# A change to a kernel

A Trainium2 kernel in raw Bass. Each change is traced through the code before it is run; then its result is given, and at the end why.

## The inputs

From the reference program:

~~~python
D_MODEL = 2048
BATCH = 1
SEQ = 512
DEPTH = 1
D_PLE = 256
RMS_EPS = 1e-6
POOL_WINDOWS = (2, 4, 8, 16)
N_POOL_GROUPS = 4
POOL_GROUP_DIM = 128
D_POOL = N_POOL_GROUPS * POOL_GROUP_DIM
N_HEADS = 12
QK_NOPE_DIM = 128
QK_ROPE_DIM = 64
QK_HEAD_DIM = QK_NOPE_DIM + QK_ROPE_DIM
V_HEAD_DIM = 128
Q_LORA_RANK = 512
KV_LORA_RANK = 512
D_ATTN = N_HEADS * V_HEAD_DIM
ROPE_THETA = 10000.0
Q_BLOCK = 128
D_MIX = D_POOL + D_ATTN
D_IN = D_POOL + Q_LORA_RANK + KV_LORA_RANK + QK_ROPE_DIM
PEER_HEADS = 8
PEER_N_KEYS = 128
PEER_N_EXPERTS = PEER_N_KEYS * PEER_N_KEYS
PEER_TOPK = 16
PEER_HALF_DIM = 128
PEER_QUERY_DIM = 2 * PEER_HALF_DIM
PEER_TOKEN_CHUNK = 128
PEER_V_SCALE = 0.5
kernel_name = "hymba_pool_mla_peer_block"
_drawn_inputs = setup_inputs
def setup_inputs(seed: int = 0) -> dict:
    key = jax.random.key(seed)
    ks = jax.random.split(key, 24)
    f32 = jnp.float32
    nrm = lambda k, shape, sc: jax.random.normal(k, shape, f32) * sc
    gain = lambda k, shape: 1.0 + 0.02 * jax.random.normal(k, shape, f32)
    L = DEPTH
    return {
        "x": jax.random.normal(ks[0], (BATCH, SEQ, D_MODEL), f32),
        "p": jax.random.normal(ks[1], (DEPTH, BATCH, SEQ, D_PLE), f32),
        "positions": jnp.broadcast_to(jnp.arange(SEQ, dtype=jnp.int32), (BATCH, SEQ)),
        "mix_norm_g": gain(ks[2], (L, D_MODEL)),
        "w_in": nrm(ks[3], (L, D_MODEL, D_IN), D_MODEL ** -0.5),
        "pool_w": nrm(ks[4], (L, N_POOL_GROUPS, POOL_GROUP_DIM, POOL_GROUP_DIM), POOL_GROUP_DIM ** -0.5),
        "pool_scale": gain(ks[5], (L, D_POOL)),
        "q_norm_g": gain(ks[6], (L, Q_LORA_RANK)),
        "w_uq": nrm(ks[7], (L, Q_LORA_RANK, N_HEADS * QK_HEAD_DIM), Q_LORA_RANK ** -0.5),
        "kv_norm_g": gain(ks[8], (L, KV_LORA_RANK)),
        "w_ukv": nrm(ks[9], (L, KV_LORA_RANK, N_HEADS * (QK_NOPE_DIM + V_HEAD_DIM)), KV_LORA_RANK ** -0.5),
        "w_o": nrm(ks[10], (L, D_MIX, D_MODEL), D_MIX ** -0.5),
        "ffn_norm_g": gain(ks[11], (L, D_MODEL)),
        "peer_wq": nrm(ks[12], (L, D_MODEL, PEER_HEADS * PEER_QUERY_DIM), D_MODEL ** -0.5),
        "peer_sub_keys": nrm(ks[13], (L, PEER_HEADS, 2, PEER_N_KEYS, PEER_HALF_DIM), PEER_HALF_DIM ** -0.5),
        "peer_u": nrm(ks[14], (L, PEER_N_EXPERTS, D_MODEL), D_MODEL ** -0.5),
        "peer_v": nrm(ks[15], (L, PEER_N_EXPERTS, D_MODEL), PEER_V_SCALE),
        "ple_norm_g": gain(ks[16], (L, D_MODEL)),
        "ple_w_gate": nrm(ks[17], (L, D_MODEL, D_MODEL), D_MODEL ** -0.5),
        "ple_w_proj": nrm(ks[18], (L, D_PLE, D_MODEL), D_PLE ** -0.5),
        "final_norm_g": gain(ks[19], (D_MODEL,)),
    }
def setup_inputs(seed=0):
    import zlib
    import numpy as np
    out = dict(_drawn_inputs(seed))
    spreads = {}
    factors = {'pool_scale': 18.488,
     'q_norm_g': 5.738,
     'kv_norm_g': 4.477,
     'ple_norm_g': 64.0,
     'final_norm_g': 8.472,
     'ffn_norm_g': 5.907}
    for name, (base, spread) in spreads.items():
        noise = np.random.default_rng([zlib.crc32(name.encode()), seed]).standard_normal(out[name].shape)
        drawn = base * np.exp(spread * noise) if base else spread * noise
        out[name] = __import__('jax').numpy.asarray(drawn.astype(out[name].dtype))
    for name, factor in factors.items():
        out[name] = (out[name] * factor).astype(out[name].dtype)
    return out
~~~

## The kernel

This version passes the check below. Parts that the changes do not touch are left out, as marked.

~~~python
from contextlib import ExitStack
import concourse.bass as bass
import numpy as np
from concourse import mybir
F32 = mybir.dt.float32
F32R = mybir.dt.float32r
BF16 = mybir.dt.bfloat16
U32 = mybir.dt.uint32
I32 = mybir.dt.int32
ALU = mybir.AluOpType
ACT = mybir.ActivationFunctionType
AX = mybir.AxisListType
P = 128
T = 512
D = 2048
DC = D // P
# ... lines 17 to 19 left out
LC = 512 // P
QK = 192
SCALE = QK ** -0.5
WINDOWS = (2, 4, 8, 16)
PH = 8
# ... lines 25 to 33 stand in the diff
U_HEAD0 = U_IN + N_IN
HEAD_HALF = 6
U_V = U_HEAD0 + 1
# ... lines 37 to 40 left out
GROUP = 4
N_GROUPS = NK // GROUP
# ... lines 43 to 50 left out
N_PEER = PER_GROUP * N_GROUPS
# ... lines 52 to 55 left out
C_IDENT, C_IOTA, C_MASK, C_DUP = 0, 128, 256, 384
C_GAIN = 512
# ... lines 58 to 64 stand in the diff
N_OH = ONE_TB * TB // OH
# ... lines 66 to 72 stand in the diff
                w_o, w_q, keys, u_t, u_rows, v_t, v, w_proj, w_gate, out_t):
# ... lines 74 to 80 stand in the diff
        K = 1024
        raw_whole = at("raw_whole", 0, [P, 16, P])
        raw = [raw_whole[:, 8 * s:8 * s + 8, :] for s in range(2)]
        w_hi = [at(f"w_hi{s}", (8 + 8 * s) * K, [P, 16, P], F32R) for s in range(2)]
        w_lo = [at(f"w_lo{s}", (24 + 8 * s) * K, [P, 16, P], F32R) for s in range(2)]
        h_at, one, two, rest = 40 * K, 72 * K, 136 * K, 200 * K
        h = at("h", h_at, [P, DC, T])
        x1_hi = at("x1_hi", one, [P, DC, T], F32R)
        v_all = at("v_all", one, [P, DC, T])
# ... lines 90 to 97 stand in the diff
        ident_b = at("ident_b", rest + K + 512, [P, P], BF16)
        mask_b = at("mask_b", rest + K + 768, [P, P], BF16)
        gain = at("gain", rest + 2 * K, [P, N_GAIN])
        rope_c = at("rope_c", rest + 2 * K + 320, [P, 3])
        p_inv = at("p_inv", rest + 2 * K + 352, [P, 4, 16])
        neg_max = at("neg_max", rest + 2 * K + 640, [P, TC])
        row_sum = at("row_sum", rest + 2 * K + 672, [P, TC])
        row_inv = at("row_inv", rest + 2 * K + 704, [P, TC])
        rinv = at("rinv", rest + 3 * K, [P, T])
# ... lines 107 to 109 left out
        x_rows = at("x_rows", rest + 7 * K, [P, D])
        zeros = x_rows
        expert = at("expert", rest + 15 * K, [P, PH, TOPK], U32)
        gate_rows = at("gate_rows", rest + 15 * K + 512, [P, ROWS])
        dots = at("dots", rest + 16 * K, [P, ROWS])
        mix = at("mix", rest + 16 * K + 512, [P, ROWS])
        ident_r = at("ident_r", rest + 17 * K, [P, P], F32R)
# ... lines 117 to 128 stand in the diff
        x_acc = [at(f"x_acc{i}", two + (32 + 2 * i) * K, [P, T]) for i in range(4)]
        pos_i = at("pos_i", two + 54 * K, [P, T], I32)
# ... lines 131 to 155 left out
        picked = [at(f"picked{i}", one + (30 + 2 * i) * K, [P, TC * TOPK, TOPK], BF16) for i in range(2)]
        pos_b = at("pos_b", one + 34 * K, [P, 2, TC * TOPK, RUN], BF16)
# ... lines 158 to 165 stand in the diff
        b_pos = at("b_pos", one + 50 * K + 256, [P, TC, TOPK], U32)
        pos_hl = at("pos_hl", one + 51 * K, [P, 2, TC * TOPK], U32)
# ... lines 168 to 171 left out
        hk_ij = at("hk_ij", one, [P, N_OH, 2 * OH, RUN], BF16)
        hk_g = at("hk_g", one + 3584, [P, N_OH, 3 * OH, RUN], BF16)
        hk_gate = at("hk_gate", one + 8960, [P, N_OH * OH])
        one_ij = [at(f"one_ij{i}", one + 9856 + 4 * K * i, [P, 2 * OH, NK // RUN, RUN], BF16) for i in range(2)]
# ... lines 176 to 191 stand in the diff
        stage_b = [at("stage_b0", rest + 5 * K, [P, 4, P]), at("stage_b1", one + 60 * K, [P, 4, P])]
        raw_b_whole = at("raw_b_whole", one + 56 * K - 256, [P, 16, P])
        raw_b = [raw_b_whole[:, 8 * s:8 * s + 8, :] for s in range(2)]
        early_row = [at(f"early_row{i}", (8 + 16 * i) * K, [P, D]) for i in range(2)]
        row = [at(f"row{i}", one + o, [P, D])
               for i, o in enumerate((row_at_one, row_at_one + 8 * K, 40 * K - 256, 48 * K - 256))]
# ... lines 198 to 205 left out
        bank = [ctx.enter_context(nc.psum_tensor(f"bank{i}", [P, T], F32)) for i in range(8)]
        def sem(name):
            return ctx.enter_context(nc.semaphore(name))
# ... lines 209 to 267 left out
        spill_out = sem("spill_out")
# ... lines 269 to 273 left out
        hk_ready = sem("hk_ready")
# ... lines 275 to 282 left out
        e_scaled, e_gelu, e_gated, e_hi, e_ready = (
            sem(f"e_{n}") for n in ("scaled", "gelu", "gated", "hi", "ready"))
# ... lines 285 to 290 stand in the diff
        row_in = [sem(f"row_in{i}") for i in range(4)]
        row_done = sem("row_done")
        dots_gelu, mix_ready = sem("dots_gelu"), sem("mix_ready")
        acc_turned, acc_added = sem("acc_turned"), sem("acc_added")
# ... lines 295 to 306 left out
        def a_slot(m, par):
            return m if m or not par else GROUP
# ... lines 309 to 313 left out
            return tensor[:, bass.ds(n, 1), :].rearrange("p a t -> p (a t)")
        def row_loads(k):
# ... lines 316 to 332 stand in the diff
            return EARLY + sum(group_rows(j) for j in range(g))
        def first_a(g):
            since, k = (0, EARLY) if g < G_DOT else (G_DOT, 0)
            return k + sum(len(a_places(j)) for j in range(since, g))
        def first_b(g):
            return sum(len(b_places(j)) for j in range(0 if g < G_DOT else G_DOT, g))
        assert first_place(G_DOT) == ALL_ROWS and first_place(N_GROUPS - 2) == 2 * ALL_ROWS
        assert first_a(N_GROUPS - 2) == ROWS and first_b(N_GROUPS - 2) == ROWS_B
# ... lines 341 to 353 left out
                return 2
            return slot
# ... lines 356 to 362 stand in the diff
            return (q + 1) * 4 * GATE_UNITS // N_OH
        def begun(i):
# ... lines 365 to 369 left out
        def _(sp):
# ... lines 371 to 384 left out
            sp.dma_start(gain[:, :], gains).then_inc(small_in, 16)
# ... lines 386 to 392 left out
            sp.dma_start(ident[:, :], consts[:, C_IDENT:C_IDENT + P]).then_inc(const_in, 16)
# ... lines 394 to 399 left out
            sp.dma_start(pos_i[:, :], positions.to_broadcast([P, T])).then_inc(const_in, 16)
# ... lines 401 to 412 left out
            for n in range(2, HEADS):
                load_unit(n + U_HEAD, head_w(n))
                if n - 2 < 2 * PUT_TB:
                    b, half = divmod(n - 2, 2)
                    sp.dma_start(g_dram[b, :, 64 * half:64 * half + 64, :],
                                 zeros[:, :].rearrange("p (i t) -> p i t", t=TB)).then_inc(zeros_stored, 16)
# ... lines 419 to 493 left out
        def _(pe):
            def passes(out, blk, slot, m_hi, m_lo, first, last):
                pe.matmul(out, w_hi[slot][:, blk, :], m_hi, start=first, stop=False)
                pe.matmul(out, w_hi[slot][:, blk, :], m_lo, start=False, stop=False)
                return pe.matmul(out, w_lo[slot][:, blk, :], m_hi, start=False, stop=last)
            def half_in(u, s):
                pe.wait_ge(lo_ready, 2 * u + 1 + s)
            def unit(u, slot, out, x_hi, x_lo, before=None, quarter_done=None):
                for b in range(16):
# ... lines 503 to 506 left out
                    mm = passes(out, b, slot, x_hi(b), x_lo(b), b == 0, b == 15)
# ... lines 508 to 537 left out
            def latent_sum(i):
                pe.wait_ge(lat_sq, i + 1)
                pe.wait_ge(stat_var, i + 1)
                for c in range(LC):
                    mm = pe.matmul(bank[7][:, :], ones[:, :], sq_l[:, c, :], start=(c == 0), stop=(c == LC - 1))
# ... lines 543 to 571 left out
            def turn_probs(hd, t):
# ... lines 573 to 578 left out
                for c in range(t + 1):
                    mm = pe.transpose(out[:, c * P:(c + 1) * P], prob[:, t * (t + 1) // 2 + c, :], ident[:, :])
                mm.then_inc(turned, 1)
            def mix_head(hd, par):
# ... lines 583 to 585 left out
                for c in range(TC):
                    mm = pe.matmul(bank[6][:, c * P:T], v_h[par][:, c, :], prob_t[:, c, c * P:T],
# ... lines 588 to 610 left out
            def values(n):
                slot = (U_V + n) % 2
                for t in range(TC):
                    ts = slice(t * P, (t + 1) * P)
# ... lines 615 to 617 left out
                    for c in range(LC):
# ... lines 619 to 624 left out
                        mm = pe.matmul(out, l_lo[1][:, c, ts], hi_c, start=False, stop=(c == LC - 1))
# ... lines 626 to 655 left out
            def key_scores(n, k):
                pe.wait_ge(q_ready, n + 1)
                for t in range(TC):
                    mm = pe.matmul(bank[2 + k][:, t * P:(t + 1) * P], q_f[k][:, t * P:(t + 1) * P],
# ... lines 660 to 684 left out
            def sparse_rows(i):
                if i >= 2:
                    pe.wait_ge(rows_out, i - 1)
                for n in (2 * i, 2 * i + 1):
                    pe.wait_ge(stage_ready, n + 1)
                    for j in range(2):
                        k = 2 * (n - 2 * i) + j
                        mm = pe.transpose(bank[6 + i % 2][:, k * P:(k + 1) * P], stage[n % 4][:, j, :], ident[:, :])
                    mm.then_inc(stage_used, 1)
            def sparse_rows_b(i):
# ... lines 695 to 699 left out
                for j in range(4):
                    mm = pe.transpose(bank[6 + i % 2][:, j * P:(j + 1) * P], stage_b[i % 2][:, j, :], ident[:, :])
# ... lines 702 to 704 left out
            def last_scores(quarter):
                if quarter == 1:
                    pe.wait_ge(s_ready, 2 * PH - 2)
# ... lines 708 to 715 left out
            pe.wait_ge(s_ready, 2 * PH - 1)
            pe.matmul(bank[2][:, 0:2], rinv[:, T - P:T], ident[:, 0:2], start=True, stop=True)
            pe.wait_ge(stage_ready, 9)
            pe.matmul(bank[2][:, 2:4], stage[0][:, 0, :], ident[:, 0:2], start=True, stop=True).then_inc(col_made, 1)
            for e in range(3, 6):
                alone(e)
            pe.wait_ge(topk_step, PER_TOPK * PH)
            pe.wait_ge(s_ready, 2 * PH)
            pe.wait_ge(col_made, 2)
            for i in range(3):
                for t in range(1, TCD):
                    mm = pe.transpose(bank[i][:, t * P:(t + 1) * P],
                                      sel[i][:, t, :, :].rearrange("p h k -> p (h k)"), ident[:, :])
                mm.then_inc(hk_turned, 1)
            for e in range(6, PLAIN):
                alone(e)
            def g_group(q, s, first=False):
                pe.wait_ge(oh_g, q + 1)
                for half in range(2):
                    out = bank[6 + half]
                    if not first:
                        pe.wait_ge(g_out, 2 * q - 1 + half)
                    for t in range(4):
                        o = 4 * half + t
                        for part in range(3):
                            mm = pe.matmul(out[:, t * P:(t + 1) * P],
# ... lines 742 to 744 left out
                    mm.then_inc(g_done, 1)
            def gate_unit(i):
# ... lines 747 to 751 left out
                if i < GATE_UNITS - 1:
                    spill(2 * (PH - 1) + e, e % 2, U_ALONE + e, (U_ALONE + e) % 2, quarter_done=quarter_done)
                else:
                    unit_dense(U_PEER, U_PEER % 2, 0, quarter_done=quarter_done)
            def turn_acc(i):
                if i >= 2:
                    pe.wait_ge(acc_added, i - 1)
                for j in range(4):
                    c = 4 * i + j
# ... lines 761 to 771 stand in the diff
                if scaled is not None:
                    pe.wait_ge(e_scaled, scaled)
                unit_dense(u, slot, b)
            def late_product(g, par, u, slot):
                half_in(u, 0)
                half_in(u, 1)
                for i, m in enumerate((0, 3, 1, 2)):
                    if i == 0:
                        pe.wait_ge(e_ready, GROUP * g + GROUP - 1)
                    elif i == 3:
                        pe.wait_ge(e_ready, GROUP * g + GROUP)
                    for c in range(4):
# ... lines 784 to 790 stand in the diff
                if q == 0:
                    pe.wait_ge(e_ready, GROUP * g + GROUP)
                half_in(u, 0)
                half_in(u, 1)
                for c in range(4):
                    if not (first and q == 0):
# ... lines 797 to 803 stand in the diff
                for k, scaled in enumerate((g * GROUP, g * GROUP + 1, g * GROUP + 3)[:2 if last else 3]):
                    first_product(peer_unit(g, k), peer_slot(k, par), (1 + k + par) % 2,
# ... lines 806 to 831 left out
            for n in range(DC):
# ... lines 833 to 837 left out
                elif 2 <= n < 6:
                    pe.wait_ge(v_added, 16 * N_GROUPS - 5 + n)
                for c in range(2):
                    mm = passes(bank[n % 8][:, :], b + c, u % 2, pt_hi[:, c, :], pt_lo[:, c, :], c == 0, c == 1)
                mm.then_inc(weights_used if n % 8 == 7 else proj_done, 1)
# ... lines 843 to 854 left out
            def column_sums(out, squares):
                for q in range(TC):
                    mm = pe.matmul(out[:, 2 * q:2 * q + 2], squares[:, q * P:(q + 1) * P], ones[:, 0:2],
# ... lines 858 to 869 left out
            for q in range(TC):
                pe.wait_ge(diag_ready, q + 1)
                mm = pe.matmul(bank[5][:, q * P:(q + 1) * P], ones[:, :], diag[:, q, :], start=True, stop=True)
            mm.then_inc(stat_sum, 1)
        @block.scalar
        def _(act):
# ... lines 876 to 981 left out
            for g in range(4):
                act.wait_ge(pool_mixed, g + 1)
                act.activation(x1_hi[:, g, :], bank[2 + g][:, :], ACT.Copy,
                               scale=gain[:, G_POOL - C_GAIN + g:G_POOL - C_GAIN + g + 1]).then_inc(pool_hi, 1)
# ... lines 986 to 994 left out
            def residual_out(n, k):
# ... lines 996 to 998 left out
                act.activation(chunk(x2_hi, n), chunk(h, n), ACT.Copy,
                               scale=gain[:, bass.ds(n + G_FFN - C_GAIN, 1)])\
# ... lines 1001 to 1010 left out
            def score_out(n, k):
                act.wait_ge(s_done, n + 1)
                act.activation(s_f[k][:, :, :].rearrange("p t n -> p (t n)"), bank[2 + k][:, :], ACT.Copy)\
# ... lines 1014 to 1017 left out
            def spill(n, k, u):
                if not isinstance(n, int) or n >= 1:
# ... lines 1020 to 1026 stand in the diff
            std(3, rinv)
            hi(U_WQ + 2, U_WQ % 2)
            score_out(0, 0)
# ... lines 1030 to 1044 left out
            def rows_stage(n):
                if n >= 4:
                    act.wait_ge(stage_used, n - 3)
                for j in range(2):
                    c = 2 * n + j
                    ins = act.activation(stage[n % 4][:, j, :], h[:, c, T - P:T], ACT.Copy,
                                         scale=gain[:, c + G_FFN - C_GAIN:c + G_FFN - C_GAIN + 1])
                ins.then_inc(stage_ready, 1)
            def rows_evict(i):
                act.wait_ge(stage_used, 2 * i + 2)
                act.activation(x_rows[:, 4 * P * i:4 * P * (i + 1)], bank[6 + i % 2][:, :], ACT.Copy).then_inc(rows_out, 1)
# ... lines 1056 to 1058 left out
            for e in range(PLAIN):
# ... lines 1060 to 1064 left out
                if e == 3:
                    act.wait_ge(col_made, 1)
                    act.activation(rinv_col[:, :], bank[2][:, 0:4], ACT.Copy).then_inc(col_made, 1)
                    gates(PH - 1)
                spill(2 * (PH - 1) + e, e % 2, U_ALONE + e)
                if e < 2:
                    rows_evict(2 * e)
                    rows_evict(2 * e + 1)
                if e == 0:
# ... lines 1074 to 1110 stand in the diff
                    act.wait_ge(g_done, 2 * ((TB // OH) * b + q) + half + 1)
                    t0 = OH * q + 4 * half
                    act.activation(g_blk[s][:, :, t0:t0 + 4].rearrange("p i t -> p t i"),
                                   bank[6 + half][:, :].rearrange("p (t i) -> p t i", i=NK), ACT.Copy)\
                       .then_inc(g_out, 1)
            def hi_half(e, half):
                hi(U_ALONE + e, (U_ALONE + e) % 2, halves=(half,))
# ... lines 1118 to 1122 left out
            def gate_set(q):
# ... lines 1124 to 1130 left out
                for i in range(GATE_UNITS):
                    if begun(i) == q:
# ... lines 1133 to 1139 stand in the diff
            def rows_evict_b(i):
                act.wait_ge(stage_b_used, i + 1)
# ... lines 1142 to 1144 left out
                act.activation(x_rows_b[:, 4 * P * i:4 * P * (i + 1)], bank[6 + i % 2][:, :], ACT.Copy).then_inc(rows_out, 1)
            def gelu(j):
                act.wait_ge(e_scaled, j + 1)
                act.activation(h_g[:, :, :], by_blocks(h_s), ACT.Gelu_apprx_tanh).then_inc(e_gelu, 1)
            def gated_hi(j, a):
                act.wait_ge(e_gated, j + 1)
                act.activation(by_blocks(a_hi[a]), h_a[:, :, :], ACT.Copy).then_inc(e_hi, 1)
            def activate(j, a):
                gelu(j)
# ... lines 1154 to 1160 stand in the diff
                    act.wait_ge(acc_step, ACC + c)
                act.activation(sq_h[c % 2][:, :], h[:, c, :], ACT.Square).then_inc(h3_sq, 1)
            def peer_group(g, par, first=False, last=False):
                p = g * GROUP + 1
# ... lines 1165 to 1169 left out
                if first:
# ... lines 1171 to 1174 left out
                    act.wait_ge(g_done, 2 * (TB // OH) * ONE_TB)
# ... lines 1176 to 1255 left out
        def _(dve):
# ... lines 1257 to 1263 left out
            def lo_peer(g, k, par, halves=(0, 1), first=False):
# ... lines 1265 to 1269 left out
                for s in halves:
                    dve.wait_ge(hi_ready, 2 * u + s + 1)
                    dve.tensor_tensor(w_lo[slot][:, 8 * s:8 * s + 8, :], raw_two[x][s][:, :, :],
                                      w_hi[slot][:, 8 * s:8 * s + 8, :].bitcast(F32), ALU.subtract).then_inc(lo_ready, 1)
            def inverse(k, buf, n):
                dve.wait_ge(stat_sum, k + 1)
                dve.tensor_scalar(buf[:, :], bank[7][:, :], 1.0 / n, EPS, ALU.mult, ALU.add).then_inc(stat_var, 1)
# ... lines 1277 to 1280 left out
            for c in range(DC):
# ... lines 1282 to 1284 left out
                dve.scalar_tensor_tensor(x1_lo[:, c, :], h[:, c, :], gain[:, c:c + 1],
                                         x1_hi[:, c, :].bitcast(F32), ALU.mult, ALU.subtract).then_inc(x1_ready, 1)
            lo(1, 1)
            dve.wait_ge(const_in, 16 * 8)
# ... lines 1289 to 1296 stand in the diff
                   .then_inc(x_added, 1)
            def in_evict(u, slot):
                dve.wait_ge(weights_used, u + 1)
                dve.tensor_tensor(chunk(z, u), bank[slot][:, :], rinv[:, :], ALU.mult).then_inc(in_out, 1)
# ... lines 1301 to 1306 left out
            for i in range(1, 4):
                dve.wait_ge(x_added, 3 + i)
                dve.tensor_tensor(x_acc[0][:, :], x_acc[0][:, :], x_acc[i][:, :], ALU.add).then_inc(x_added, 1)
# ... lines 1310 to 1316 left out
            def rope_do(ins):
                rope[0] += 1
                ins.then_inc(rope_step, 1)
# ... lines 1320 to 1337 left out
            def latent(i):
                inverse(i + 1, rinv_l, LC * P)
                for c in range(LC):
                    zc = z[:, 4 * i + c, :]
                    dve.scalar_tensor_tensor(zc, zc, gain[:, G_Q - C_GAIN + 4 * i + c:G_Q - C_GAIN + 4 * i + c + 1],
                                             rinv_l[:, :], ALU.mult, ALU.mult).then_inc(lat_norm, 1)
# ... lines 1344 to 1461 left out
            LOWEST = -3.0e38
            def top16(step, values, index, src, cut, n, mid=lambda: None, late=lambda: None):
                for t in range(TC):
                    ins = dve.max(values[:, t, 0:8], src[:, t, 0:n])
                step(ins, max_next=True)
                for t in range(TC):
                    dve.max_index(index[:, t, 0:8], values[:, t, 0:8], src[:, t, 0:n])
                    ins = dve.match_replace(cut[:, t, 0:n], values[:, t, 0:8], src[:, t, 0:n], LOWEST)
                step(ins, max_next=True)
                mid()
                for t in range(TC):
                    ins = dve.max(values[:, t, 8:16], cut[:, t, 0:n])
                step(ins, max_next=True)
                late()
                for t in range(TC):
                    ins = dve.max_index(index[:, t, 8:16], values[:, t, 8:16], cut[:, t, 0:n])
# ... lines 1478 to 1488 left out
            def keys_and_gates(step, hd, between=lambda: None):
# ... lines 1490 to 1503 left out
                for p in range(2):
                    ins = dve.tensor_tensor(
# ... lines 1506 to 1577 left out
            def row_mix(k, b, loads, before, part_b=False):
# ... lines 1579 to 1585 left out
                dve.scalar_tensor_tensor(to[:, :], row[b][:, :], column(mix_b if part_b else mix, k), to[:, :],
                                         ALU.mult, ALU.add).then_inc(row_done, 1)
# ... lines 1588 to 1591 left out
            def split_gates():
# ... lines 1593 to 1595 left out
                dve.wait_ge(hk_ready, 2)
                for part in range(2):
                    dve.tensor_tensor(gates_left, gates_left, first_of(part), ALU.subtract).then_inc(hk_split, 1)
                    dve.wait_ge(hk_split, 2 * part + 1)
                    dve.tensor_copy(hk_g[:, :, OH * (part + 1):OH * (part + 2), :],
                                    gates_left.unsqueeze(3).to_broadcast([P, N_OH, OH, RUN])).then_inc(hk_split, 1)
                    dve.wait_ge(hk_split, 2 * part + 2)
            def one_hots(q, s):
# ... lines 1604 to 1607 left out
                dve.tensor_tensor(one_ij[s][:, :, :, :], iota_b[:, None, :, :].to_broadcast(both),
                                  hk_ij[:, q, :, :].unsqueeze(2).to_broadcast(both), ALU.is_equal).then_inc(oh_ij, 1)
                dve.wait_ge(oh_ij, q + 1)
                for part in range(3):
                    ins = dve.tensor_tensor(one_g[s][:, OH * part:OH * (part + 1), :, :], one_ij[s][:, 0:OH, :, :],
                                            hk_g[:, q, OH * part:OH * (part + 1), :].unsqueeze(2).to_broadcast(runs),
                                            ALU.mult)
                ins.then_inc(oh_g, 1)
            split_gates()
            dve.wait_ge(hk_ready, 5)
# ... lines 1618 to 1636 left out
            def scale(j, m, par, n, u=None, b=None):
                if m == GROUP - 1:
                    dve.wait_ge(h_in[par], 16 * n + 16)
                    dve.tensor_tensor(by_quarters(h_s), h_pre[par][:, :, :], by_quarters(rinv), ALU.mult)\
# ... lines 1641 to 1647 stand in the diff
                dve.tensor_tensor(h_a[:, :, :], h_g[:, :, :], g_tile[par][:, :, m, :], ALU.mult).then_inc(e_gated, 1)
            def gated_lo(j, m, par):
                a = a_slot(m, par)
                dve.wait_ge(e_hi, j + 1)
                dve.tensor_tensor(by_blocks(a_lo[a]), h_a[:, :, :], by_blocks(a_hi[a]).bitcast(F32), ALU.subtract)\
                   .then_inc(e_ready, 1)
            def add_acc(i):
                dve.wait_ge(acc_turned, i + 1)
                hc = h[:, 4 * i:4 * i + 4, T - P:T]
# ... lines 1657 to 1665 stand in the diff
                    if last and k == 6:
                        lo(U_PROJ, U_PROJ % 2, halves=(s,))
                    elif first and k == 7:
# ... lines 1669 to 1678 left out
                if first:
                    lo_half(1, 0)
                    lo_half(1, 1)
                    dve.wait_ge(g_done, 2 * (TB // OH) * ONE_TB)
# ... lines 1683 to 1713 left out
                def add_v(q, c):
# ... lines 1715 to 1718 left out
                    hc = h[:, 4 * q + c, 0:TD]
                    dve.tensor_tensor(hc, bank[2 + c][:, 0:TD], hc, ALU.add).then_inc(v_added, 1)
                for q in range(4):
# ... lines 1722 to 1738 left out
                        gated_lo(p + 3, 0, 1 - par)
                    elif q == 2:
# ... lines 1741 to 1746 stand in the diff
                    add_v(q, 3)
                    if last:
                        for c in range(2 * q, 2 * q + 2):
                            third_lo(c)
            def third_lo(c):
                dve.wait_ge(x3_hi_ready, c + 1)
                dve.scalar_tensor_tensor(x2_lo[:, c, :], h[:, c, :],
                                         gain[:, G_PLE - C_GAIN + c:G_PLE - C_GAIN + c + 1],
                                         x2_hi[:, c, :].bitcast(F32), ALU.mult, ALU.subtract).then_inc(x3_ready, 1)
# ... lines 1756 to 1775 left out
            def mixes_of(g):
                def mix_a(s):
                    n = first_place(g) + a_places(g)[s]
                    if g == G_DOT and s == 0:
                        dve.wait_ge(dots_gelu, 2)
                        dve.tensor_tensor(mix_b[:, :], mix_b[:, :], gate_rows_b[:, :], ALU.mult)
                        dve.tensor_tensor(mix[:, :], mix[:, :], gate_rows[:, :], ALU.mult).then_inc(mix_ready, 1)
# ... lines 1783 to 1853 left out
        def _(pool):
# ... lines 1855 to 1929 left out
            for k in range(2 * EARLY - 4, TOPK):
                put_gate_of(PH - 1, k)
            pool.wait_ge(row_done, EARLY)
            pool.wait_ge(g_done, 2 * (TB // OH) * ONE_TB)
            pool.wait_ge(g_in[0], 16)
            for k in range(EARLY, EARLY + 2):
# ... lines 1936 to 1942 stand in the diff
            for g in range(G_DOT, N_GROUPS - 2):
                load_group(g, v)
            for c in range(DC):
                pool.wait_ge(h3_sq, c + 1)
                pool.wait_ge(acc_step, ACC + c + 1)
                pool.tensor_tensor(acc[:, :], acc[:, :], sq_h[c % 2][:, :], ALU.add).then_inc(acc_step, 1)
def _units(w, rows, cols):
# ... lines 1950 to 2007 left out
    got = run_bass_kernel_spmd(nc, [{f"in_{n}": v for n, v in arrays.items()}], core_ids=[0])
    return got.results[0]["out_t"].transpose(2, 1, 0).reshape(1, T, D)
~~~

## The check

Each version is built for the chip and then run in the instruction-level simulator with its race detector on. The run must end, and the outputs must be finite and agree with the reference within bounds. A version can fail by a data race, a semaphore race, a deadlock, NaN or inf, wrong values, a read of memory that it has not written, or a refusal by the build. The simulator fills memory that was never written with NaN and refuses most reads of bytes that still belong to an earlier tile.

## Change 1, to the kernel above

~~~diff
--- before.py
+++ after.py
@@ -25,9 +25,11 @@
 TOPK = 16
 NK = 128
 HK = PH * TOPK
-TD = 352
+TD = 342
+TW = 352
 TCD = TD // P + 1
-TK = 32
+TK = 42
+SHARE = 3
 D_PLE = 256
 U_IN = 0
 N_IN = 13
@@ -58,7 +60,7 @@
 G_MIX, G_FFN, G_PLE, G_FIN, G_Q, G_KV, G_POOL = (C_GAIN + o for o in (0, 16, 32, 48, 64, 68, 72))
 N_GAIN = 76
 TB = 32
-N_TB = TD // TB
+N_TB = TW // TB
 PUT_TB = P // TB
 ONE_TB = N_TB - PUT_TB
 OH = 8
@@ -66,7 +68,7 @@
 RUN = 4
 ROWS = HK
 EARLY = 8
-ROWS_B = TK
+ROWS_B = -(-HK // SHARE)
 ALL_ROWS = ROWS + ROWS_B
 G_DOT = 15
 def build_block(nc, x_t, p_t, positions, gains, consts, rope_cols, pool_inv, w_in, pool_w, w_head, w_v,
@@ -74,7 +76,7 @@
     ctx = ExitStack()
     with ctx:
         base = (nc.sbuf_base + 63) // 64 * 64
-        h_dram = nc.dram_tensor("spilled_scores", (N_GROUPS, P, TD), F32, kind="Internal").ap()
+        h_dram = nc.dram_tensor("spilled_scores", (N_GROUPS, P, TW), F32, kind="Internal").ap()
         g_dram = nc.dram_tensor("gate_matrix", (N_TB, P, NK, TB), F32, kind="Internal").ap()
         def at(name, offset, shape, dtype=F32):
             return nc.alloc_sbuf_tensor_at(name, shape, dtype, offset=base + offset)
@@ -90,8 +92,8 @@
         x1_lo = at("x1_lo", one + 32 * K, [P, DC, T], F32R)
         x2_hi = at("x2_hi", two, [P, DC, T], F32R)
         x2_lo = at("x2_lo", two + 32 * K, [P, DC, T], F32R)
-        w_hi.append(x2_hi[:, :, TD:TD + P])
-        w_lo.append(x2_lo[:, :, TD:TD + P])
+        w_hi.append(x2_hi[:, :, TW:TW + P])
+        w_lo.append(x2_lo[:, :, TW:TW + P])
         ident = at("ident", rest, [P, P])
         iota = at("iota", rest + 512, [P, P])
         ones = at("ones", rest + K, [P, P])
@@ -117,12 +119,12 @@
         rinv_col = at("rinv_col", rest + 17 * K + 512, [P, 4])
         stage = [at("stage0", rest + 16 * K, [P, 2, P]), at("stage1", one + 60 * K + 512, [P, 2, P]),
                  at("stage2", one + 55 * K, [P, 2, P]), at("stage3", one + 56 * K, [P, 2, P])]
-        fold = at("fold", rest + 17 * K + 576, [P, TK])
-        expert_c = at("expert_c", rest + 17 * K + 704, [P, PH, TOPK], U32)
-        expert_b = at("expert_b", rest + 18 * K + 192, [P, ROWS_B], U32)
-        gate_rows_b = at("gate_rows_b", rest + 18 * K + 320, [P, ROWS_B])
+        fold = at("fold", rest + 2 * K + 736, [P, TK])
+        expert_c = at("expert_c", rest + 17 * K + 576, [P, PH, TOPK], U32)
+        expert_b = at("expert_b", rest + 18 * K + 64, [P, ROWS_B], U32)
+        gate_rows_b = at("gate_rows_b", rest + 18 * K + 256, [P, ROWS_B])
         dots_b = at("dots_b", rest + 18 * K + 448, [P, ROWS_B])
-        mix_b = at("mix_b", rest + 18 * K + 576, [P, ROWS_B])
+        mix_b = at("mix_b", rest + 18 * K + 640, [P, ROWS_B])
         z = at("z", h_at, [P, N_IN, T])
         win = [at(f"win{i}", h_at + (26 + 2 * i) * K, [P, T]) for i in range(2)]
         sq_x = at("sq_x", two, [P, DC, T])
@@ -158,8 +160,8 @@
         ranks = at("ranks", one + 35 * K, [P, TOPK], BF16)
         sel = [at(f"sel{i}", one + (42 + 2 * i) * K, [P, TC, PH, TOPK]) for i in range(3)]
         pair_e = at("pair_e", one + 59 * K, [P, 2, TOPK])
-        cell = at("cell", rest + 18 * K + 704, [P, PH, TOPK], U32)
-        put_gate = at("put_gate", rest + 19 * K + 192, [P, PH, TOPK])
+        cell = at("cell", rest + 18 * K + 832, [P, PH, TOPK], U32)
+        put_gate = at("put_gate", rest + 19 * K + 320, [P, PH, TOPK])
         t_v = [at(f"t_v{i}", one + 48 * K + 256 * i, [P, TC, TOPK]) for i in range(2)]
         t_i = [at(f"t_i{i}", one + 49 * K + 256 * i, [P, TC, TOPK], U32) for i in range(2)]
         b_v = at("b_v", one + 50 * K, [P, TC, TOPK])
@@ -176,16 +178,16 @@
         one_g = [at(f"one_g{i}", one + 9856 + 8 * K + 6 * K * i, [P, 3 * OH, NK // RUN, RUN], BF16) for i in range(2)]
         iota_b = at("iota_b", one + 9856 + 20 * K, [P, NK // RUN, RUN], BF16)
         g_blk = [at(f"g_blk{i}", one + (30 + 16 * i) * K, [P, NK, TB]) for i in range(2)]
-        h_out = at("h_out", one + 62 * K, [P, TD])
-        H = TD * 4
+        h_out = at("h_out", one + 62 * K, [P, TW])
+        H = TW * 4
         row_at_one = 10 * H
         beside = [at(f"beside{i}", two + 32 * K * i, [P, DC, T]) for i in range(2)]
-        a_hi = [at(f"a_hi{i}", one + H * i, [P, TD], F32R) for i in range(5)]
-        a_lo = [at(f"a_lo{i}", one + (H * (5 + i) if i < 4 else row_at_one + 16 * K), [P, TD], F32R) for i in range(5)]
-        h_s = at("h_s", one + 9 * H, [P, TD])
-        g_tile = [x2[:, 0:N_TB, TD:TD + P].rearrange("p b (m t) -> p b m t", m=GROUP) for x2 in beside]
-        h_pre = [x2[:, N_TB:N_TB + 4, TD:TD + TD // 4] for x2 in beside]
-        h_g, h_a = (x2[:, 0:N_TB, TD + P:T] for x2 in beside)
+        a_hi = [at(f"a_hi{i}", one + H * i, [P, TW], F32R) for i in range(5)]
+        a_lo = [at(f"a_lo{i}", one + (H * (5 + i) if i < 4 else row_at_one + 16 * K), [P, TW], F32R) for i in range(5)]
+        h_s = at("h_s", one + 9 * H, [P, TW])
+        g_tile = [x2[:, 0:N_TB, TW:TW + P].rearrange("p b (m t) -> p b m t", m=GROUP) for x2 in beside]
+        h_pre = [x2[:, N_TB:N_TB + 4, TW:TW + TW // 4] for x2 in beside]
+        h_g, h_a = (x2[:, 0:N_TB, TW + P:T] for x2 in beside)
         row_acc = x_rows
         x_rows_b = at("x_rows_b", one + 32 * K - 256, [P, D])
         row_acc_b = x_rows_b
@@ -285,6 +287,7 @@
         v_done = sem("v_done")
         v_added = sem("v_added")
         fold_made, expert_b_in = sem("fold_made"), sem("expert_b_in")
+        b_cleared = sem("b_cleared")
         stage_ready, stage_used = sem("stage_ready"), sem("stage_used")
         stage_b_ready, stage_b_used = sem("stage_b_ready"), sem("stage_b_used")
         rows_out, col_made = sem("rows_out"), sem("col_made")
@@ -316,17 +319,19 @@
             return k // 2 + 1 if k < EARLY else (k - EARLY) // 4 + 1 + (EARLY // 2 if k % 4 < 2 else 0)
         def group_rows(g):
             if g < 2:
-                return (2, 10)[g]
+                return (3, 11)[g]
             if g < G_DOT:
-                return 10 if g in (4, 8, 12) else 11
-            return 10 if g % 3 == 0 else 11
+                return 12 if g % 2 == 0 and g < 14 else 11
+            return 12 if g % 5 in (1, 3) else 11
         def row_positions(g):
-            skipped = {2: (0, 1, 2, 3, 4, 5, 7, 9, 10), 10: (7,), 11: ()}[group_rows(g)]
-            return tuple(p for p in range(11) if p not in skipped)
+            skipped = {3: (0, 1, 2, 3, 4, 5, 7, 9, 11), 11: (11,), 12: ()}[group_rows(g)]
+            return tuple(p for p in range(12) if p not in skipped)
         def b_places(g):
             if g < 2:
-                return ((), (8, 9))[g]
-            return (3, 6, 9) if g in (3, 5, 7, 9, 16, 17) else (5, 8)
+                return ((), (8, 9, 10))[g]
+            if g in (G_DOT, 22):
+                return 5, 8
+            return (2, 4, 7, 10) if g == 2 else (3, 6, 9)
         def a_places(g):
             return tuple(n for n in range(group_rows(g)) if n not in b_places(g))
         def first_place(g):
@@ -356,7 +361,7 @@
         def by_blocks(tile):
             return tile[:, :].rearrange("p (b t) -> p b t", t=TB)
         def by_quarters(tile):
-            return tile[:, 0:TD].rearrange("p (c r) -> p c r", c=4)
+            return tile[:, 0:TW].rearrange("p (c r) -> p c r", c=4)
         def spilled(n):
             return n * GROUP + GROUP - 1
         def quarters_before(q):
@@ -761,11 +766,13 @@
                     mm = pe.transpose(bank[6 + i % 2][:, j * P:(j + 1) * P], row_acc[:, c * P:(c + 1) * P], ident[:, :])
                 mm.then_inc(acc_turned, 1)
             def fold_acc_b():
-                pe.wait_ge(acc_added, 3)
-                for c in range(DC):
-                    mm = pe.matmul(bank[6][:, c * TK:(c + 1) * TK], row_acc_b[:, c * P:(c + 1) * P], fold[:, :],
-                                   start=True, stop=True)
-                mm.then_inc(acc_turned, 1)
+                for half in range(2):
+                    pe.wait_ge(acc_added, 3 + half)
+                    for c in range(DC // 2):
+                        k = DC // 2 * half + c
+                        mm = pe.matmul(bank[6 + half][:, c * TK:(c + 1) * TK], row_acc_b[:, k * P:(k + 1) * P],
+                                       fold[:, :], start=True, stop=True)
+                    mm.then_inc(acc_turned, 1)
             for i in range(GATE_UNITS):
                 gate_unit(i)
             def first_product(u, slot, b, scaled):
@@ -784,7 +791,7 @@
                         if i == 0:
                             pe.wait_ge(v_added, 16 * g - 3 + c)
                         a = a_slot(m, par)
-                        mm = passes(bank[2 + c][:, 0:TD], 4 * m + c, slot, a_hi[a][:, :], a_lo[a][:, :], i == 0, i == 3)
+                        mm = passes(bank[2 + c][:, 0:TD], 4 * m + c, slot, a_hi[a][:, 0:TD], a_lo[a][:, 0:TD], i == 0, i == 3)
                         if i == 3:
                             mm.then_inc(v_done if c < 3 else weights_used, 1)
             def second_product(g, par, q, u, slot, first=False):
@@ -797,7 +804,7 @@
                         pe.wait_ge(v_added, 16 * g + 4 * q - 3 + c)
                     for m in range(GROUP):
                         a = a_slot(m, par)
-                        mm = passes(bank[2 + c][:, 0:TD], 4 * m + c, slot, a_hi[a][:, :], a_lo[a][:, :],
+                        mm = passes(bank[2 + c][:, 0:TD], 4 * m + c, slot, a_hi[a][:, 0:TD], a_lo[a][:, 0:TD],
                                     m == 0, m == GROUP - 1)
                     mm.then_inc(v_done if c < 3 else weights_used, 1)
             def peer_group(g, par, first=False, last=False, turn=False):
@@ -1020,7 +1027,7 @@
                     alone()
                     act.wait_ge(spill_stored, 16 * n)
                 act.wait_ge(weights_used, u + 1)
-                act.activation(h_out[:, :], bank[4 + k][:, 0:TD], ACT.Copy).then_inc(spill_out, 1)
+                act.activation(h_out[:, :], bank[4 + k][:, 0:TW], ACT.Copy).then_inc(spill_out, 1)
                 act.wait_ge(spill_out, n + 1)
                 act.dma_start(h_dram[n], h_out[:, :]).then_inc(spill_stored, 16)
             hi(U_WQ + 1, (U_WQ + 1) % 2)
@@ -1074,37 +1081,43 @@
                     rows_stage(4)
                     rows_stage(5)
                 if e == 1:
-                    act.activation(stage[0][:, 0, :].rearrange("p (q t) -> p q t", t=TK),
-                                   rinv[:, TD:TD + TK].unsqueeze(1).to_broadcast([P, 4, TK]), ACT.Copy).then_inc(stage_ready, 1)
+                    act.activation(stage[0][:, 0, 0:SHARE * TK].rearrange("p (q t) -> p q t", t=TK),
+                                   rinv[:, TD:TD + TK].unsqueeze(1).to_broadcast([P, SHARE, TK]), ACT.Copy)
+                    act.activation(stage[0][:, 0, SHARE * TK:P], rinv[:, TD:TD + P - SHARE * TK], ACT.Copy)\
+                       .then_inc(stage_ready, 1)
                 if e == 5:
                     def spread(i):
-                        return bank[i][:, P:TD].rearrange("p (q t) -> p q t", t=OH).unsqueeze(3)\
+                        return bank[i][:, P:TW].rearrange("p (q t) -> p q t", t=OH).unsqueeze(3)\
                             .to_broadcast([P, N_OH, OH, RUN])
                     act.wait_ge(hk_turned, 3)
-                    act.activation(hk_gate[:, :], bank[2][:, P:TD], ACT.Copy).then_inc(hk_ready, 1)
+                    act.activation(hk_gate[:, :], bank[2][:, P:TW], ACT.Copy).then_inc(hk_ready, 1)
                     act.activation(hk_g[:, :, 0:OH, :], spread(2), ACT.Copy).then_inc(hk_ready, 1)
                     act.activation(iota_b[:, :, :].rearrange("p a r -> p (a r)"), iota[:, :], ACT.Copy).then_inc(hk_ready, 1)
                     for i in range(2):
                         act.activation(hk_ij[:, :, OH * i:OH * (i + 1), :], spread(i), ACT.Copy).then_inc(hk_ready, 1)
                     act.wait_ge(topk_step, PER_TOPK * PH)
                     hi(U_ALONE + PLAIN - 1, (U_ALONE + PLAIN - 1) % 2, halves=(0,))
-                    for q in range(4):
+                    act.wait_ge(b_cleared, 2)
+                    for q in range(SHARE):
                         if q == 2:
                             hi(U_ALONE + PLAIN - 1, (U_ALONE + PLAIN - 1) % 2, halves=(1,))
-                        ts = slice(TK * q, TK * (q + 1))
-                        act.dma_start(expert_b[ts, :], expert_c[P - TK:P, 2 * q:2 * q + 2, :].rearrange("p a k -> p (a k)"))\
+                        ts, n = slice(TK * q, TK * (q + 1)), min(ROWS_B, HK - ROWS_B * q)
+                        ks = slice(ROWS_B * q, ROWS_B * q + n)
+                        act.dma_start(expert_b[ts, 0:n], expert_c[P - TK:P, :, :].rearrange("p a k -> p (a k)")[:, ks])\
                            .then_inc(expert_b_in, 16)
-                        act.dma_start(gate_rows_b[ts, :],
-                                      sel[2][P - TK:P, TCD - 1, 2 * q:2 * q + 2, :].rearrange("p a k -> p (a k)"))\
+                        act.dma_start(gate_rows_b[ts, 0:n],
+                                      sel[2][P - TK:P, TCD - 1, :, :].rearrange("p a k -> p (a k)")[:, ks])\
                            .then_inc(expert_b_in, 16)
             def rows_stage_b(i):
                 if i >= 2:
                     act.wait_ge(stage_b_used, i - 1)
                 for j in range(4):
                     c = 4 * i + j
-                    ins = act.activation(stage_b[i % 2][:, j, :].rearrange("p (q t) -> p q t", t=TK),
-                                         h[:, c, TD:TD + TK].unsqueeze(1).to_broadcast([P, 4, TK]), ACT.Copy,
-                                         scale=gain[:, c + G_FFN - C_GAIN:c + G_FFN - C_GAIN + 1])
+                    g = gain[:, c + G_FFN - C_GAIN:c + G_FFN - C_GAIN + 1]
+                    act.activation(stage_b[i % 2][:, j, 0:SHARE * TK].rearrange("p (q t) -> p q t", t=TK),
+                                   h[:, c, TD:TD + TK].unsqueeze(1).to_broadcast([P, SHARE, TK]), ACT.Copy, scale=g)
+                    ins = act.activation(stage_b[i % 2][:, j, SHARE * TK:P], h[:, c, TD:TD + P - SHARE * TK], ACT.Copy,
+                                         scale=g)
                 ins.then_inc(stage_b_ready, 1)
             def g_evict(b, s, q):
                 for half in range(2):
@@ -1133,7 +1146,7 @@
                         hi_half(PLAIN + i + 1, 1)
                     if ended(i) == q and i < GATE_UNITS - 1:
                         spill_alone(PLAIN + i)
-            act.wait_ge(expert_b_in, 16 * 8)
+            act.wait_ge(expert_b_in, 16 * 2 * SHARE)
             rows_stage_b(0)
             for q in range(N_OH):
                 gate_set(q)
@@ -1154,7 +1167,7 @@
                 gated_hi(j, a)
             def third_hi(c):
                 act.wait_ge(v_added, 16 * (N_GROUPS - 1) + c + 1)
-                act.wait_ge(acc_added, 5)
+                act.wait_ge(acc_added, 6)
                 act.activation(x2_hi[:, c, :], h[:, c, :], ACT.Copy,
                                scale=gain[:, G_PLE - C_GAIN + c:G_PLE - C_GAIN + c + 1]).then_inc(x3_hi_ready, 1)
                 if c >= 2:
@@ -1289,8 +1302,10 @@
             dve.tensor_copy(ident_b[:, :], ident[:, :]).then_inc(consts_done, 1)
             dve.tensor_copy(mask_b[:, :], mask_f[:, :]).then_inc(consts_done, 1)
             dve.tensor_copy(ident_r[:, :], ident[:, :]).then_inc(consts_done, 1)
-            dve.tensor_reduce(fold[:, :], ident[:, :].rearrange("p (q t) -> p t q", t=TK), AX.X, ALU.add)\
+            dve.tensor_reduce(fold[:, :], ident[:, 0:SHARE * TK].rearrange("p (q t) -> p t q", t=TK), AX.X, ALU.add)\
                .then_inc(fold_made, 1)
+            dve.memset(expert_b[:, :], 0).then_inc(b_cleared, 1)
+            dve.memset(gate_rows_b[:, :], 0.0).then_inc(b_cleared, 1)
             def add_squares(i):
                 dve.wait_ge(sq_ready, 4 * i + 4)
                 dve.tensor_reduce(x_acc[i][:, :], sq_x[:, 4 * i:4 * i + 4, :].rearrange("p c t -> p t c"), AX.X, ALU.add)\
@@ -1641,7 +1656,7 @@
                        .then_inc(e_scaled, 1)
                     return
                 dve.wait_ge(weights_used, u + 1)
-                dve.tensor_tensor(h_s[:, :], bank[b][:, 0:TD], rinv[:, 0:TD], ALU.mult).then_inc(e_scaled, 1)
+                dve.tensor_tensor(h_s[:, :], bank[b][:, 0:TW], rinv[:, 0:TW], ALU.mult).then_inc(e_scaled, 1)
             def gate(j, m, par, n):
                 dve.wait_ge(e_gelu, j + 1)
                 dve.wait_ge(g_in[par], 16 * n + 16)
@@ -1657,9 +1672,11 @@
                 dve.tensor_tensor(hc, bank[6 + i % 2][:, :].rearrange("p (c k) -> p c k", k=P), hc, ALU.add)\
                    .then_inc(acc_added, 1)
             def add_acc_b():
-                dve.wait_ge(acc_turned, 5)
-                hc = h[:, :, TD:TD + TK]
-                dve.tensor_tensor(hc, bank[6][:, :].rearrange("p (c k) -> p c k", k=TK), hc, ALU.add).then_inc(acc_added, 1)
+                for half in range(2):
+                    dve.wait_ge(acc_turned, 5 + half)
+                    hc = h[:, DC // 2 * half:DC // 2 * (half + 1), TD:TD + TK]
+                    dve.tensor_tensor(hc, bank[6 + half][:, 0:DC // 2 * TK].rearrange("p (c k) -> p c k", k=TK), hc, ALU.add)\
+                       .then_inc(acc_added, 1)
             def peer_group(g, g2, par, first=False, last=False, rows=lambda position: None, turn=False):
                 p = g * GROUP + 1
                 def lo_half(k, s):
@@ -1741,6 +1758,8 @@
                         rows(9)
                     elif q == 1:
                         rows(7)
+                    elif q == 3:
+                        rows(11)
                     add_v(q, 2)
                     if turn and q == 0:
                         add_acc_b()
@@ -1936,7 +1955,7 @@
                 load_row(k)
             for s in range(2):
                 pool.wait_ge(g_stored[s], 16 * ((ONE_TB + 1 - s) // 2))
-            pool.wait_ge(expert_b_in, 16 * 8)
+            pool.wait_ge(expert_b_in, 16 * 2 * SHARE)
             pool.wait_ge(raw_loaded[1], 16 * (peer_unit(0, 3) + 1))
             for g in range(G_DOT):
                 load_group(g, u_rows, start=0 if g else 2)
~~~

### Trace

1. The hunks, in order.
- Constants: TD 352→342, TW=352, TK 32→42, SHARE=3. N_TB now comes from TW, ROWS_B is 43, ALL_ROWS is 171.
- `h_dram`, the third weight slot, `h_out`, `a_hi`, `a_lo`, `h_s`, `g_tile`, `h_pre`, `h_g` and `h_a` are sized by TW.
- `fold`, `expert_c`, `expert_b`, `gate_rows_b`, `mix_b`, `cell` and `put_gate` move. Semaphore `b_cleared` is new.
- The row schedule functions change, and `by_quarters` uses TW.
- `fold_acc_b` and `add_acc_b` become two halves, on banks 6 and 7.
- Second products read `a_*[:, 0:TD]`. `spill`, `spread` and `scale` use TW.
- The copies into `stage[0]` and `stage_b` become 3×42 plus 2 columns. Six DMAs fill the b tables, whose waits become 96. `third_hi` waits for 6.
- DVE gets a 126-column fold reduce, two memsets and `rows(11)`.

2. Constants. 342//128+1=3, so TCD is unchanged. N_TB=11, ONE_TB=7, N_OH=224/8=28. ROWS_B=ceil(128/3)=43. TD+TK=384=T-P, so the three token ranges 0..341, 342..383 and 384..511 tile 512.

3. Addresses from `rest`, in bytes.
- `fold` starts at 2K+736 and takes 168, ending at 2K+904. `row_inv` ends at 2K+720 and `rinv` starts at 3K, so it is clear.
- `rinv_col` ends at 17K+528. `expert_c` spans 17K+576..18K+64.
- `expert_b` is 64..236, `gate_rows_b` 256..428, `dots_b` 448..620, `mix_b` 640..812, all from 18K.
- `cell` is 18K+832..19K+320 and `put_gate` ends at 19K+832.
The top is 204800+19456+832=225088, which is 128 above the old top of 224960. 224 KiB is 229376, leaving 4288 for `base`, whose value is not printed. Nothing printed overlaps the moved tiles.

4. The TW columns. The third weight slot is x2 columns 352..479, `h_g` is 480..511 (32 wide), and `h_pre` is 11..14 by 88. All are as before. `by_blocks` of 352 gives 11×32 and `by_quarters` gives 4×88. The tiles still hold 352 tokens, and only 0:342 enters `bank[2 + c][:, 0:TD]`, is added by `add_v` and lands in `h`. Tokens 342..351 are therefore not counted twice.

5. Does `h_s = bank[b][:, 0:TW]` read columns the dense product did not write? The body of `unit_dense` is left out. If it stopped at 342, columns 342..351 would hold older data: `in_evict` reads banks 0 and 1 across 512 columns, and the pool activation reads banks 4 and 5 the same way. The second products cut those columns off. No printed line fails either way.

6. b tables. q=0 takes expert columns 0..42 into partitions 0..41, q=1 takes 43..85 into 42..83, q=2 takes 86..127 (n=42) into 84..125. The source partitions `P - TK:P` are 86..127 of token tile 2, tokens 342..383. These are DMAs, and the shapes match at [42,43], [42,43], [42,42]. Column 42 of partitions 84..125 and all of partitions 126 and 127 come from the memsets: expert 0, gate 0. ACT waits `b_cleared` 2 before the DMAs, which orders the overlapping writes. Both increments are DVE's, and the memsets precede that point with no dependence on ACT's late stage.

7. Completion: 6 DMAs × 16 = 96 = 16*2*SHARE, the full total, waited by ACT and by Pool. Pool's gather through `expert_b` thus also follows the memset through ACT. `gate_rows_b` is next read by DVE after `dots_gelu` 2, which ACT raises after its own wait on 96.

8. Staging. `stage[0][:, 0, 0:126]` takes rinv 342..383 three times and 126:128 takes rinv 342..343, so all 128 columns are written. Only the second ACTIVATE increments. The Trainium skill's ScalarE queue is strict FIFO, and `rows_stage` signals its pairs in the same way. Is stage 0 still being read by PE? At e==1 `rows_evict(3)` first waits `stage_used` 8, past stage 4's use. `stage_b` behaves likewise: the wait precedes both copies of each block, and the second copy of the last block signals.

9. Padding partitions 126 and 127 carry tokens 342 and 343, expert row 0 and gate 0, so the mix is a finite number times 0. `fold` reduces `ident[:, 0:126]`: fold[p,t]=1 where p mod 42 = t for p<126, and zero on 126 and 127. The partial sums fold correctly.

10. Fold products. Half 0 writes 8×42=336 columns of bank 6 for chunks 0..7, half 1 the same in bank 7 for chunks 8..15. 336 fits in 512. Each product starts and stops alone, so clearing written-bits in a bank loses nothing. Bank 6 was last read by `add_acc(2)` (acc_added 3), bank 7 by `add_acc(3)` (acc_added 4), and the waits are 3 and 4. `acc_turned` becomes 5 and 6, which DVE awaits in order, and `acc_added` ends at 6, which `third_hi` awaits.

11. Could the new wait for 4 form a cycle? `add_acc(3)` needs `acc_turned` 4, which PE raises in `turn_acc(3)`. The DVE place of `add_acc(3)` relative to `add_v`, and PE's place for the fold, are left out. Printed lines show no cycle. Bank 7 is next written by the projection n=7, after the waits on `v_added` for n=2..5, which DVE raises after `add_acc_b`.

12. Schedule. Groups 0..14: 3+11+6×12+7×11=163, plus 8 gives 171. Groups 15..29: 16, 18, 21, 23, 26, 28 have 12, nine have 11, so 72+99=171, reaching 342. b counts: 3+4+12×3=43 in the first pass, and 2+2+13×3=43 in the second. a counts are 128 in both. Both asserts hold. Every b place is below its group's row count (10<11 in group 1, 10<12 in group 2).

13. Positions. A 3-row group uses 6, 8, 10; an 11-row one uses 0..10; a 12-row one uses 0..11. `rows(11)` stands in `elif q == 3`, after `rows(7)` at q=1 and `rows(9)` at q=2. The head of that chain, guarding `gated_lo(p + 3, 0, 1 - par)`, is left out. Were it q==3, position 11 would be skipped and the row count would stall; were it q==0, each 12-row group makes its last call in order. The printed lines do not decide this.

14. Group 0 has a third row, k=10, loaded by `load_group(0, start=2)`. It uses buffer 2, over the `g_blk` and `sel` region. Pool has waited `g_stored` on both slots and `expert_b_in` 96 beforehand, so both uses have ended. `row_in` remains indexed by `row_loads(k)`, which does not depend on the group sizes.

15. Weighing. Sizes, counts, partitions and semaphore totals close. The riskiest new accesses are the DMA writes over the cleared `expert_b`, closed by `act.wait_ge(b_cleared, 2)`, and the bank 7 fold, closed by `pe.wait_ge(acc_added, 3 + half)`. Residual risk lies in the hidden guard of the `rows(11)` chain and the hidden place of `add_acc(3)`, where a fault would be a hang. The forecast is a pass.

Verdict before the run: it passes the check (chance of passing: 75 in 100).

### Result

The version passed the check. It also gave the right result on a Trainium2 chip.

## Why change 1 passed

A near version was refused by the build:

~~~text
AssertionError: matmul output free dimension mismatch: expected 352 (rhs free dimension), but got 342
  line 831, in _: peer_group(0, 0, first=True)
  line 830, in peer_group: second_product(g, par, q, u, slot, first)
  line 807, in second_product: mm = passes(bank[2 + c][:, 0:TD], 4 * m + c, slot, a_hi[a][:, :], a_lo[a][:, :],
  line 501, in passes: pe.matmul(out, w_hi[slot][:, blk, :], m_hi, start=first, stop=False)
~~~

From that version to this one:

~~~diff
--- before.py
+++ after.py
@@ -792,5 +792,5 @@
                             pe.wait_ge(v_added, 16 * g - 3 + c)
                         a = a_slot(m, par)
-                        mm = passes(bank[2 + c][:, 0:TD], 4 * m + c, slot, a_hi[a][:, :], a_lo[a][:, :], i == 0, i == 3)
+                        mm = passes(bank[2 + c][:, 0:TD], 4 * m + c, slot, a_hi[a][:, 0:TD], a_lo[a][:, 0:TD], i == 0, i == 3)
                         if i == 3:
                             mm.then_inc(v_done if c < 3 else weights_used, 1)
@@ -805,5 +805,5 @@
                     for m in range(GROUP):
                         a = a_slot(m, par)
-                        mm = passes(bank[2 + c][:, 0:TD], 4 * m + c, slot, a_hi[a][:, :], a_lo[a][:, :],
+                        mm = passes(bank[2 + c][:, 0:TD], 4 * m + c, slot, a_hi[a][:, 0:TD], a_lo[a][:, 0:TD],
                                     m == 0, m == GROUP - 1)
                     mm.then_inc(v_done if c < 3 else weights_used, 1)
~~~

The change splits one width into two. TD becomes 342, the tokens that the dense product adds to `h`. TW stays 352, so that spills, `by_blocks` (11 × 32) and `by_quarters` (4 × 88) keep their shapes. `a_hi` and `a_lo` are now `[P, TW]`, while the second products write `bank[2 + c][:, 0:TD]`. The easiest place to break is a matmul with one width on each side.

The near version's message gives the rule for a matmul outside DoubleRow: the output's free size must equal the moving operand's, "expected 352 (rhs free dimension), but got 342". Its trace names `second_product`, whose operands were `a_hi[a][:, :]` and `a_lo[a][:, :]`. This version passes `a_hi[a][:, 0:TD], a_lo[a][:, 0:TD]`, so both sides are 342. `late_product` had the same mismatch. The build stopped before reaching it, so its own refusal is not run. In the kernel before the change the full tiles were safe because they were declared `[P, TD]`, with TD 352.

`add_v` itself reads `bank[2 + c][:, 0:TD]` and writes `h[:, 4 * q + c, 0:TD]`, so tokens 342 to 351 stay out of that sum. They belong to the folded rows, which `add_acc_b` adds at `TD:TD + TK`. Two banks hold those sums, 8 × 42 = 336 columns each, since 16 × 42 = 672 exceeds 512.

The trace in hindsight. The forecast was right. Step 4 comes nearest to the deciding place: "only 0:342 enters `bank[2 + c][:, 0:TD]`". It uses the cut to rule out double counting and never sets the operand width against the output width, which is what the near version's build refused.

The recounts hold: 163 + 8 = 171, 72 + 99 = 171, 43 and 43 b rows, 336 columns, 6 × 16 = 96, top byte 225088.

Steps 5, 7, 11 and 13 rested in part on left-out lines: the body of `unit_dense`, the increments of `dots_gelu`, the place of `add_acc(3)` and the head of the `rows(11)` chain. The simulator pass settles these doubts for the simulator, and the stated chip run gave the right result.

To carry over. When one width constant is split into a storage width and a smaller product width, compare the output slice and the moving operand of each matmul that uses the resized tiles, and check that the columns cut off are added elsewhere once.
